# A change to a kernel

A Trainium2 kernel in raw Bass. Each change is traced through the code before it is run; then its result is given, and at the end why.

## The inputs

From the reference program:

~~~python
D_MODEL = 1024
BATCH = 1
SEQ = 256
DEPTH = 2
HEAD_DIM = 64
HEADS_PER_GROUP = 8
DILATION_GROUPS = ((128, 1), (512, 4), (2048, 16))
N_GROUPS = len(DILATION_GROUPS)
N_ATTN_HEADS = N_GROUPS * HEADS_PER_GROUP
QKV_WIDTH = N_ATTN_HEADS * HEAD_DIM
ATTN_OUT = HEADS_PER_GROUP * HEAD_DIM
CONV_WIDTH = D_MODEL
CONV_K = 3
D_FF = ((8 * D_MODEL // 3) + 127) // 128 * 128
IN_WIDTH = 3 * QKV_WIDTH + 3 * CONV_WIDTH + 2 * D_MODEL
NUM_BUCKETS = 32
MAX_DISTANCE = 2048
BLOCK = 128
N_SUB = 3
EPS = 1e-6
NEG_INF = -1e30
MLSTM_INNER = 2 * D_MODEL
MLSTM_HEADS = 4
MLSTM_HEAD_DIM = MLSTM_INNER // MLSTM_HEADS
MLSTM_CONV = 4
QKV_BLOCK = 4
MLSTM_CHUNK = 128
S5_GROUP = 16
S5_GROUPS = D_MODEL // S5_GROUP
S5_STATE = 64
S5_CHUNK = 128
DT_MIN = 0.001
DT_MAX = 0.1
D_FF_2 = 2816
N_EXPERTS = 8
TOP_K = 2
N_EVEN = (DEPTH + 1) // 2
N_ODD = DEPTH // 2
DEEPNORM_ALPHA = (2 * DEPTH) ** 0.25
DEEPNORM_BETA = (8 * DEPTH) ** -0.25
LN_EPS = 1e-5
_drawn_inputs = setup_inputs
def setup_inputs(seed=0):
    out = dict(first_inputs(seed))
    for name, value in second_inputs(seed + 1).items():
        if name != "x":
            out[name + "_2"] = value
    return out
def setup_inputs(seed=0):
    import zlib
    import numpy as np
    out = dict(_drawn_inputs(seed))
    spreads = {}
    factors = {'ada_b_2': 3.736,
     'ln_mix_g_2': 3.49,
     'ln_mix_b_2': 3.45,
     'ln_ffn_g_2': 3.708,
     'ln_ffn_b_2': 3.578,
     'mlstm_conv_b_2': 8.0,
     'mlstm_norm_w_2': 8.0,
     'mlstm_skip_2': 8.0,
     's5_lambda_re_2': 64.0,
     's5_lambda_im_2': 64.0,
     's5_b_re_2': 64.0,
     's5_b_im_2': 62.944,
     's5_c_re_2': 41.848,
     's5_c_im_2': 59.536,
     's5_log_dt_2': 60.096,
     's5_b_glu_2': 8.0}
    for name, (base, spread) in spreads.items():
        noise = np.random.default_rng([zlib.crc32(name.encode()), seed]).standard_normal(out[name].shape)
        drawn = base * np.exp(spread * noise) if base else spread * noise
        out[name] = __import__('jax').numpy.asarray(drawn.astype(out[name].dtype))
    for name, factor in factors.items():
        out[name] = (out[name] * factor).astype(out[name].dtype)
    return out
~~~

## The kernel

This version passes the check below. Parts that the changes do not touch are left out, as marked.

~~~python
from contextlib import ExitStack
import numpy as np
import concourse.bass as bass
from concourse import mybir
F32 = mybir.dt.float32
U32 = mybir.dt.uint32
I32 = mybir.dt.int32
ALU = mybir.AluOpType
ACT = mybir.ActivationFunctionType
AX = mybir.AxisListType.X
P = 128
D = 1024
S = 256
DEPTH = 2
DT = D // P
TT = S // P
# ... lines 17 to 25 left out
MT = 16
# ... lines 27 to 52 left out
class Linear:
    def __init__(self, chunks, groups, width, source, adas=0, head=0, order=None, fast=None, odd=0, **also):
        self.chunks, self.groups, self.width, self.source = chunks, groups, width, source
        self.adas, self.also, self.head = adas, also, head
        self.full, self.free = [0] * BANKS, [0] * BANKS
        self.at = []
        self.fast, self.fasts, self.odd = fast, 0 if fast is None else chunks - fast, odd
        self.pairs, self.depth = groups // 2, width // P // groups // 2
        for j in range(chunks):
            row = []
            if fast is not None and j >= fast:
                for b, many in zip(TRIOS[(j - fast) % len(TRIOS)], (3, 2, 1)):
# ... lines 65 to 78 left out
        self.order = [("main", 0)] * head + [(kind, n) for j in range(max(chunks, adas))
                                             for kind, n, many in (("ada", j, adas), ("main", j + head, chunks)) if n < many]
        if order:
            seen = {"main": 0, "ada": 0}
            self.order = []
            for c in order:
                kind = "main" if c == "m" else "ada"
                self.order.append((kind, seen[kind]))
                seen[kind] += 1
        self.main_at = {n: pos for pos, (kind, n) in enumerate(self.order) if kind == "main"}
        both = bool(chunks and adas)
        self.rounds = (min(chunks - head, adas) if both else max(chunks, adas)) // SLOTS if fast is None else 0
        self.step = 2 if both else 1
    def counts(self):
        c = {"chunk": self.chunks + self.adas, "of " + self.source: self.chunks, **self.also}
# ... lines 94 to 101 left out
class Rounds:
    def __init__(self, rounds, chunks, depth, source):
        self.rounds, self.depth, self.source = rounds, depth, source
        self.edges = [depth * sum(chunks[:c]) * P for c in range(len(chunks) + 1)]
        self.per_full, self.per_free = [0] * LIN, [0] * LIN
        self.at, n = [], 0
        for groups in chunks:
# ... lines 109 to 129 left out
class Made:
    def __init__(self, chunks):
        self.chunks = chunks
    def counts(self):
        return {"chunk": self.chunks, "free0": 4, "full0": 4, "free2": 4, "full2": 4}
# ... lines 135 to 142 left out
def stages():
    up_rms = lambda src, order: Linear(11, 4, 32 * P, src, order.count("a"), 1, order, 1, biased=2,
                                       token_sums=4, silu=10, mid=10, mid_sums=11)
    down = lambda src: Linear(4, 2, 44 * P, src)
    down_fast = lambda src: Linear(4, 2, 44 * P, src, 2, 0, "mamamm", 0, 1, x_tile=DT)
# ... lines 148 to 152 left out
    prologue = {
        "load_x": with_(uses(b0=1, b1=1, b2=1, b3=1), cond_in=16, cond_set=1, x_tile=DT),
        "bias_rows": uses(b4=1),
        "ada0": Linear(0, 4, 32 * P, "none", adas=4),
    }
    layer = {
        "norm0": norm, "up0": up_rms("up", "mmmammammammamm"), "down0": down_fast("down"),
        "norm1": norm,
        "qk": Linear(6, 4, 32 * P, "w_qk", 2, 1, "mmammamm", 1, biased=4, token_sums=4),
        "v": Linear(3, 4, 32 * P, "w_v", 2, 0, "mamam", 0),
        "logits0": logits,
        "ccch": Linear(4, 4, 32 * P, "w_ccch", 2, 0, "mamamm", 0, 1, u_set=4),
        "logits1": logits,
        "cb": Linear(2, 4, 32 * P, "w_cb"),
        "logits2": with_(logits, maxima=1),
        "gate_a": Linear(2, 4, 32 * P, "w_gates", 2), "mix0": mix,
        "gate_b": Linear(2, 4, 32 * P, "w_gates", gate_c=1), "mix1": mix,
        "weigh": with_(uses(b4=1), weighted=1), "mix2": with_(mix, **uses(b6=1, b7=1)),
        "conv_out": Linear(2, 4, 32 * P, "w_conv_out"),
        "combine": with_(uses(b4=1, b5=1), shares=2, mixed=MIX),
        "attn_out": Linear(1, 8, 32 * P, "w_attn_out", merged=DT),
        "wo": Linear(2, 4, 32 * P, "w_o"), "cond": {"cond_in": 16, "cond_set": 1},
        "norm2": norm, "up2": up_rms("up", "mmmmmammmammm"), "down2": down_fast("down"),
    }
# ... lines 177 to 183 stand in the diff
        "gates": with_(uses(b4=1), gate_rows=1, gate_size=1, gate_logs=1, rows=1),
        "vtok": Linear(1, 8, 16 * P, "m_v_again"),
        "rows_t": with_(uses(b4=1, b5=1, b6=1), floor=1, decays=1),
        "scores": uses(b0=1, b1=1, b2=1, b3=1),
        "numer": with_(uses(b0=2, b1=2, b2=2, b3=2, b7=1), mvar=MH, mroot=MH, mscale=MH),
        "h_t": with_(uses(b4=2, b5=2, b6=2, b7=2), mh=MT),
        "m_out": Linear(4, 2, 32 * P, "m_out", 3, order="mamamam"), "ln0": ln_fused,
        "up3": Linear(11, 4, 32 * P, "up_3", 11, order="ma" * 11, fast=1, token_sums=4, silu=10, mid=10), "down3": down("down_3"),
# ... lines 192 to 196 left out
        "glu": Linear(4, 4, 32 * P, "glu"), "ln2": with_(ln_fused, x_last=1),
        "router": with_(uses(b4=3, b5=1), top=1, ratio=1, gate=1, picked=1),
# ... lines 199 to 227 left out
        self.name, self.what, self.rep = name, plan.stage[name], rep
        self.base, self.period = plan.base[name], plan.period[name]
    def of(self, signal, k=0, i=0, per=0):
        n = self.base.get(signal, 0) + k
        for reg, step in ((self.rep, self.period.get(signal, 0)), (i, per)):
            if isinstance(reg, int):
                n = n + reg * step
            elif step:
                n = reg * step + n
        return n
# ... lines 238 to 248 left out
def walk(p, loop, main=None, ada=None):
# ... lines 250 to 252 left out
    for pos, (kind, n) in enumerate(lin.order):
        if pos in looped:
            if pos == lin.head:
                for i in loop(lin.rounds):
                    for q, (kind, n) in enumerate(lin.order[pos:pos + span]):
# ... lines 258 to 266 left out
def at(i, step, k):
    return i * step + k if not isinstance(i, int) else i * step + k
# ... lines 269 to 275 left out
    def count(self, but=0):
# ... lines 277 to 302 left out
def build(nc, dram, out, periods):
    plan = Plan()
    with ExitStack() as ctx:
# ... lines 306 to 313 left out
        work = sb("work", [P, 112 * S])
# ... lines 315 to 343 left out
        class Fast:
            def __init__(self, sums_at, stride, tokens_at, parts_at, both_at=0, both_stride=4 * S):
                self.sums_at, self.stride, self.parts_at, self.both_at = sums_at, stride, parts_at, both_at
                self.tokens_at, self.both_stride = tokens_at, both_stride
            def weight_sum(self, lin, parity, q):
                n = lin.pairs * lin.depth * P
                c = self.sums_at + parity * self.stride + q * n
                return work[:, c:c + n]
            def token_sum(self, depth, q):
                c = self.tokens_at + q * depth * P
                return work[:, c:c + depth * P].rearrange("p (k s) -> p k s", s=P)
            def parts(self, pairs, parity):
                c = self.parts_at + parity * 4 * pairs * P
                return work[:, c:c + 4 * pairs * P].rearrange("p (n g s) -> p n g s", n=4, g=pairs)
            def both(self, parity):
                c = self.both_at + parity * self.both_stride
                return work[:, c:c + 4 * S].rearrange("p (g t s) -> p g t s", g=2, t=2)
# ... lines 361 to 366 stand in the diff
                w = ring[:, slot, 0:lin.width].rearrange("p (b i n c) -> p b i n c", b=2, i=4, n=2)
                return w[:, 0, :, 0, :], w[:, 1, :, 0, :], w[:, 0, :, 1, :], w[:, 1, :, 1, :]
            if lin.groups == 4:
                w = ring[:, slot, 0:lin.width].rearrange("p (m b c) -> p m b c", m=4, b=2)
                return w[:, 0:2, 0, :], w[:, 0:2, 1, :], w[:, 2:4, 0, :], w[:, 2:4, 1, :]
            w = ring[:, slot, 0:lin.width].rearrange("p (m i b c) -> p m i b c", m=2, b=2, c=P)
# ... lines 373 to 400 left out
        xm, zs, xc = tiles(0, MT), tiles(16, MT), tiles(32, MT)
# ... lines 402 to 455 left out
        signal = {k: sem(k.replace(" ", "_")) for k in sorted(plan.total)
                  if k != "chunk" and not k.startswith("of ")}
        bank_free = [signal[f"free{b}"] for b in range(BANKS)]
# ... lines 459 to 472 left out
        dve_done = sem("dve_done")
        pool_done = sem("pool_done")
        block = ctx.enter_context(nc.Block())
        def place(name, rep=0):
            return Place(plan, name, rep)
        def reads(p, b, k=0, i=0, per=0):
            return p.of(f"free{b}", k + 1, i, per)
        def products(p, b, k=0, i=0, per=0):
            return p.of(f"full{b}", k + 1, i, per)
        def last_ada(p):
            return p.slot(p.what.order.index(("ada", p.what.adas - 1)))
        def group_end(p, j, m, i, where):
            if m == p.what.groups - 1:
                return chunk_done[where[0]], where[1] + 2
            b, k, _ = p.what.at[j][m]
            return bank_full[b], products(p, b, k, i, 0 if isinstance(i, int) else p.what.per_full[b])
        def round_end(p, c, m, i, after=0):
            n, b, k, _ = p.what.at[c][m]
# ... lines 491 to 498 left out
        def _(sp):
# ... lines 500 to 551 left out
        def _(pe):
# ... lines 553 to 575 left out
            def fast_chunk(p, j, where, area, block, sums_set=None, block_set=None):
                lin, n = p.what, j - p.what.fast
                slot = chunk_landed(where)
                (x_b, _, x_free), (y_b, _, y_free), (z_b, _, z_free) = lin.at[j]
# ... lines 580 to 597 left out
                pe.wait_ge(bank_free[x_b], reads(p, x_b, x_free))
                product(lin, x_b, tile_of(0, 0), first_block(0), True).then_inc(bank_full[x_b], 1)
# ... lines 600 to 604 left out
                product(lin, x_b, sum_of(1), tokens(1), False).then_inc(bank_full[x_b], 1)
# ... lines 606 to 610 left out
                product(lin, x_b, tile_of(1, 0), tokens(2), False).then_inc(bank_full[x_b], 1)
# ... lines 612 to 616 left out
                product(lin, x_b, tile_of(1, 1), tokens(3), False).then_inc(chunk_done[slot], 1)
            def linear(p, moving, ready=None, after=None, reads_k=None, rms_of=None, between=None, fast=None):
                lin = p.what
                depth = lin.width // P // lin.groups
                def chunk(j, i, where):
                    if lin.fast is not None and j >= lin.fast:
                        fast_chunk(p, j, where, *fast)
                        return
                    slot = chunk_landed(where)
                    for m in range(lin.groups):
                        b, _, k_free = lin.at[j][m]
                        pe.wait_ge(bank_free[b], reads(p, b, k_free, i, 0 if isinstance(i, int) else lin.per_free[b]))
                        if rms_of and j < lin.head:
                            for k in range(DT):
                                if m == 0:
                                    pe.wait_ge(signal["raw"], rms_of.of("raw", k + 1))
                                mm = pe.matmul(psum[:, b * 512:b * 512 + S + 1],
                                               ring[:, slot, (m * DT + k) * P:(m * DT + k + 1) * P], raw[:, k, :],
                                               start=(k == 0), stop=(k == DT - 1))
                            close(mm, p, j, m, slot)
                            if m == 0:
                                norm(rms_of)
                            continue
                        for k in range(depth):
                            if ready and j == lin.head and m == 0:
                                pe.wait_ge(signal["h"], ready.of("h", k + 1))
                            if reads_k and j == 0 and m == 0:
                                pe.wait_ge(*reads_k(k))
                            w = ring[:, slot, (m * depth + k) * P:(m * depth + k + 1) * P]
                            mm = pe.matmul(half(b), w, moving(k, j * lin.groups + m),
                                           start=(k == 0), stop=(k == depth - 1))
                        close(mm, p, j, m, slot)
                        if between and (j, m) in between:
                            between[j, m]()
                    if after and j in after:
                        after[j]()
                walk(p, loop, chunk)
# ... lines 654 to 659 left out
            def idle_products(p, many):
                pe.wait_ge(bank_free[7], reads(p, 7))
                for _ in range(many):
# ... lines 663 to 692 left out
            def ffn(up, down, area, ready=None, after=None, rms_of=None):
                first = up.what.fast
                mid_set = lambda n: (signal["mid"], up.of("mid", max(n - first, 0) + 1))
                linear(up, lambda k, n: h[:, k, :], ready, rms_of=rms_of,
                       fast=(area, h_block, lambda k: (signal["token_sums"], up.of("token_sums", k)),
                             (lambda k, i: (signal["h"], ready.of("h", 4 * k + i + 1))) if ready else None))
                linear(down, lambda k, n: mid[:, k, :], after=after,
                       reads_k=(lambda k: mid_set(k // 2)) if down.what.fast is None else None,
                       fast=(downs, lambda k, t: lambda i: mid[:, 2 * i + k, half_of_tokens[t]],
                             lambda k: (signal["mid_sums"], up.of("mid_sums", up.what.also["mid_sums"])),
                             lambda k, i: mid_set(i)))
            h_block = lambda k, t: lambda i: h[:, 4 * k + i, half_of_tokens[t]]
            def logits(p, g):
                for pair in range(HG // 2):
                    f = g * HG // 2 + pair
                    heads = [(LIN + n % LIN, slice(n % 2 * HD, n % 2 * HD + HD)) for n in (2 * pair, 2 * pair + 1)]
                    for b, _ in heads:
# ... lines 710 to 770 left out
            with pe.Fori(0, DEPTH) as l:
                on = lambda name: place(name, l)
                ffn(on("up0"), on("down0"), ups, on("norm0"), rms_of=on("norm0"))
                linear(on("qk"), lambda k, n: h[:, k, :], on("norm1"), rms_of=on("norm1"),
                       fast=(mixer, h_block, lambda k: (signal["token_sums"], on("qk").of("token_sums", k)),
                             lambda k, i: (signal["h"], on("norm1").of("h", 4 * k + i + 1))))
                linear(on("v"), None, fast=(mixer, h_block))
# ... lines 778 to 780 left out
                linear(on("ccch"), None, fast=(mixer, h_block))
                logits(on("logits1"), 1)
                linear(on("cb"), lambda k, n: h[:, k, :])
                logits(on("logits2"), 2)
                linear(on("gate_a"), lambda k, n: h[:, k, :])
                mix(on("mix0"), 0, on("logits0"))
                linear(on("gate_b"), lambda k, n: h[:, k, :])
                mix(on("mix1"), 1, on("logits1"))
                weigh(on("weigh"))
                mix(on("mix2"), 2, on("logits2"))
                linear(on("conv_out"), lambda k, n: conv_t[:, k, :],
                       between={(0, 0): lambda: spread(on("combine"), on("weigh"))})
                linear(on("attn_out"), lambda k, n: o_t[:, k, :],
                       reads_k=lambda k: (signal["mixed"], on("combine").of("mixed", k + 1)))
# ... lines 795 to 801 stand in the diff
            linear(place("k"), lambda k, n: xc[:, n, :])
            linear(place("vT"), lambda k, n: xm[:, n, :])
            p = place("gates")
            pe.wait_ge(mgate_in, 48)
            pe.wait_ge(bank_free[4], reads(p, 4))
            for b in range(LIN):
                pe.wait_ge(bank_free[b], reads(place("vT"), b))
# ... lines 809 to 825 left out
            for t in range(TT):
                for b in range(LIN):
                    m = t * LIN + b
                    pe.wait_ge(bank_free[b], reads(p, b, t))
                    for n in range(4):
                        f = 4 * b + n
                        mm = pe.matmul(bank(b)[:, n * P:(n + 1) * P], xm[:, f, t * P:(t + 1) * P],
# ... lines 833 to 908 left out
            linear(place("m_out"), lambda k, n: mh[:, k, :], reads_k=lambda k: (signal["mh"], place("h_t").of("mh", k + 1)))
# ... lines 910 to 998 left out
            linear(place("glu"), lambda k, n: h[:, k, :],
# ... lines 1000 to 1045 left out
            def up_rounds(p, gp, width):
                lin = p.what
                columns = ((0, P // 2), (P // 2, P)) if width <= NARROW else ((0, P),)
                with pe.Fori(0, lin.rounds) as i:
                    for c, members in enumerate(lin.at):
                        slot = chunk_landed(p.slot(c, i))
                        for m, (n, b, _, k_free) in enumerate(members):
# ... lines 1053 to 1065 left out
            def expert(e, width):
# ... lines 1067 to 1088 left out
                for b in range(LIN):
                    if b not in [bank_of for _, bank_of, _, _ in late] or b < lists:
                        pe.wait_ge(bank_free[b], reads(p, b))
                for side in range(2):
                    for part, (first, last) in enumerate(zip(down.edges, down.edges[1:])):
                        slot = chunk_landed(p.slot(side * down.parts + part))
                        if side == 0 and part == down.parts - 1:
                            for _, b, _, _ in late:
# ... lines 1097 to 1135 left out
        def _(act):
            steps = Steps(act, periods["act"])
            def evacuate(p, mine, do, dst=None):
                lin = p.what
                def chunk(j, i, where):
                    if lin.fast is not None and j >= lin.fast:
                        return
                    if j < lin.head:
                        for m in range(4):
                            b, _, k = lin.at[j][m]
                            act.wait_ge(bank_free[b], reads(p, b, k) + 1)
                            act.activation(dst[:, m, :], dst[:, m, :], ACT.Identity, bias=cols[:, m:m + 1])\
                                .then_inc(signal["biased"], 1)
                        return
                    for m in mine:
                        b, _, k = lin.at[j][m]
                        act.wait_ge(*group_end(p, j, m, i, where))
                        do(j, m, i, half(b)).then_inc(bank_free[b], 1)
                walk(p, loop_on(act), chunk)
            def parts_out(p, j, area, spent, between=None):
                lin, n = p.what, j - p.what.fast
                (x_b, x_full, _), (y_b, y_full, _), _ = lin.at[j]
                parts = area.parts(lin.pairs, (j + lin.odd) % 2)
                x_now, y_now = (two_columns(bank(b), lin.pairs) for b in (x_b, y_b))
                if spent:
                    act.wait_ge(*spent)
                act.wait_ge(bank_full[x_b], products(p, x_b, x_full))
                act.activation(parts[:, 0], x_now, ACT.Copy).then_inc(signal["copies"], 1)
                act.wait_ge(bank_full[x_b], products(p, x_b, x_full + 1))
                act.activation(parts[:, 1], x_now, ACT.Copy).then_inc(signal["copies"], 1)
                if between:
                    between()
                act.wait_ge(bank_full[y_b], products(p, y_b, y_full))
                act.activation(parts[:, 3], y_now, ACT.Copy).then_inc(signal["copies"], 1)
                act.wait_ge(bank_full[x_b], products(p, x_b, x_full + 2))
                act.activation(parts[:, 2], x_now, ACT.Copy).then_inc(signal["copies"], 1)
            def corner_out(p, j, out):
                x_b = p.what.at[j][0][0]
                slot, use = main_slot(p, j)
                act.wait_ge(chunk_done[slot], use + 2)
                act.activation(out, two_columns(bank(x_b), 2), ACT.Copy).then_inc(bank_free[x_b], 1)
            def twice_before(p, j, prev=None):
                if j - 2 >= p.what.fast:
                    return added(p, j - 2)
                return added(prev, prev.what.chunks - 2 + j) if prev else None
            def added(p, j):
                b, _, k = p.what.at[j][1]
                return bank_free[b], reads(p, b, k) + 1
            def gated_fast(p, buf, area):
                lin = p.what
                def silu(j):
                    x_b, _, k = lin.at[j][0]
                    act.wait_ge(*added(p, j))
                    act.wait_ge(bank_free[x_b], reads(p, x_b, k) + 1)
                    gates = area.both(j % 2)[:, 0]
                    act.activation(gates, gates, ACT.Silu).then_inc(signal["silu"], 1)
                def chunk(j, i, where):
                    if j < lin.fast:
                        gated_chunk(p, ACT.Silu, buf, j, i, where)
                        return
                    n = j - lin.fast
                    parts_out(p, j, area, twice_before(p, j))
# ... lines 1198 to 1201 left out
                    corner_out(p, j, area.both(j % 2)[:, :, 1, 0:P])
                walk(p, loop_on(act), chunk)
                silu(lin.chunks - 1)
# ... lines 1205 to 1210 left out
            def down_fast(p, up, after):
# ... lines 1212 to 1214 left out
                for j in range(p.what.chunks):
                    spent = twice_before(p, j, up) if j < 2 else (signal["x_tile"], p.of("x_tile", 2 * j - 2))
                    parts_out(p, j, downs, spent, (lambda: squares(j)) if j else None)
            def gated_chunk(p, func, buf, j, i, where):
                lin = p.what
                for m in (0, 2):
                    b, _, k = lin.at[j][m]
                    if j < lin.head:
                        act.wait_ge(bank_free[b], reads(p, b, k) + 1)
                        act.activation(buf[:, m // 2, :], buf[:, m // 2, :], func, bias=cols[:, m:m + 1])\
                            .then_inc(signal["biased"], 1)
# ... lines 1226 to 1229 left out
            def gated(p, func, buf, bias_col=None):
                lin = p.what
                def chunk(j, i, where):
                    for m in (0, 2):
                        b, _, k = lin.at[j][m]
                        if j < lin.head:
                            act.wait_ge(bank_free[b], reads(p, b, k) + 1)
                            act.activation(buf[:, m // 2, :], buf[:, m // 2, :], func, bias=cols[:, m:m + 1])\
                                .then_inc(signal["biased"], 1)
# ... lines 1239 to 1246 left out
            def norm(p, squared=0):
# ... lines 1248 to 1250 left out
                if p.name == "final_norm":
# ... lines 1252 to 1280 left out
            def mix(p):
                for n in range(1, HG, 2):
                    b = n % LIN
                    act.wait_ge(bank_full[b], products(p, b, n // LIN))
                    act.activation(prob_t[:, n, :], bank(b)[:, 0:3 * P], ACT.Copy).then_inc(bank_free[b], 1)
# ... lines 1286 to 1292 left out
            for l in steps.loop("layer", DEPTH):
# ... lines 1294 to 1299 left out
                evacuate(p, (0, 2), lambda j, m, i, ps: act.activation(qk[:, 4 * j + m, :], ps, ACT.Copy), qk)
                for j in range(p.what.fast, p.what.chunks):
                    parts_out(p, j, mixer, twice_before(p, j))
                    corner_out(p, j, qk[:, 4 * j + 2:4 * j + 4, 0:P])
                p = on("v")
                for j in range(p.what.chunks):
                    parts_out(p, j, mixer, twice_before(p, j, on("qk")))
                    corner_out(p, j, vtok[:, 0, j * 512 + S:(j + 1) * 512].rearrange("p (g s) -> p g s", g=2))
                p = on("ccch")
                for j in range(p.what.chunks):
                    parts_out(p, j, mixer, twice_before(p, j, on("v")))
                    if j > 1:
                        act.wait_ge(signal["u_set"], p.of("u_set", j - 1))
                    corner_out(p, j, mixer.both((j + 1) % 2)[:, :, 1, 0:P])
# ... lines 1314 to 1319 left out
                evacuate(on("gate_b"), range(4), lambda j, m, i, ps:
                         act.activation(sig_a[:, 4 * j + m, :], ps, ACT.Sigmoid))
# ... lines 1322 to 1324 left out
                for b in (4, 5):
                    act.wait_ge(bank_full[b], products(p, b))
                    act.activation(share[:, 2 * (b - 4):2 * (b - 4) + 2, :], bank(b), ACT.Copy).then_inc(signal["shares"], 1)
                for b in (4, 5):
                    act.wait_ge(signal["shares"], p.of("shares", b - 3))
                    act.sem_inc(bank_free[b], 1)
                p = on("cond")
                act.wait_ge(signal["cond_in"], p.of("cond_in", 16))
                act.activation(cond[:, :], cond[:, :], ACT.Silu).then_inc(signal["cond_set"], 1)
                norm(on("norm2"))
# ... lines 1335 to 1342 stand in the diff
                    act.wait_ge(signal["conv"], p.of("conv", f + 1))
                    e = act.activation(xc[:, f, :], xc[:, f, :], ACT.Silu, bias=vcol("mlstm_conv_b_2", f))
                    if f == MT - 1:
                        e.then_inc(signal["xc"], 1)
            p = place("z")
            for j in range(4):
                for m in range(4):
                    b = p.what.at[j][m][0]
                    act.wait_ge(*group_end(p, j, m, 0, p.slot(p.what.order.index(("main", j)))))
# ... lines 1352 to 1356 left out
            for name, dst in (("q", mq), ("k", mk), ("vT", mvt)):
                evacuate(place(name), range(0, 16, 2), lambda j, m, i, ps:
                         act.activation(dst[:, m, :], ps, ACT.Copy))
            p = place("gates")
            act.wait_ge(bank_full[4], products(p, 4))
            for k, lo in ((4, 64), (5, 96), (6, 32)):
                e = act.activation(row(k), psum[lo:lo + MH, 4 * 512:4 * 512 + S], ACT.Copy)
# ... lines 1364 to 1369 left out
            for t in range(TT):
                for b in (0, 2):
                    act.wait_ge(*group_end(p, 0, t * LIN + b, 0, p.slot(0)))
                    act.activation(mv[:, t, b * 512:(b + 1) * 512], bank(b), ACT.Copy).then_inc(bank_free[b], 1)
# ... lines 1374 to 1411 left out
            def magnitudes():
                slot, use = place("down3").slot(place("down3").what.chunks - 1)
                act.wait_ge(chunk_done[slot], use + 2)
                act.activation(mags, s5s[:, 24, :].unsqueeze(2).to_broadcast([P, ST, NB]), ACT.Copy)\
                    .then_inc(signal["s5_waves"], 1)
            def kernels_in():
# ... lines 1418 to 1421 left out
                act.activation(lags, ones[:, 0:1].to_broadcast([P, ST * P]), ACT.Copy, scale=0.0).then_inc(act_done, steps.one())
# ... lines 1423 to 1425 left out
                for b in (4, 7):
                    act.wait_ge(bank_full[b], products(kp, b))
                    first = 16 if b == 7 else 0
                    for j in range(SB):
                        for q in range(4):
                            e = act.activation(lags[32 * j:32 * j + 32, first + q:first + 16:4, 32 * j:P],
                                               bank(b)[32 * q:32 * q + 32, :].rearrange("p (f c) -> p f c", f=4)[:, :, 0:P - 32 * j],
                                               ACT.Copy)
# ... lines 1434 to 1436 left out
            def inputs_in(g):
# ... lines 1438 to 1442 left out
                act.activation(ring[:, slot, (g % 4) * 1024:(g % 4 + 1) * 1024], psum[:, b * 512:b * 512 + 1024],
                               ACT.Copy).then_inc(bank_free[b], 1)
# ... lines 1445 to 1454 left out
            for half_of in range(2):
                f = slice(4 * half_of, 4 * half_of + 4)
                act.wait_ge(signal["h"], place("ln1").of("h", 4 * half_of + 4))
                for j, q in us_act[half_of]:
                    act.activation(us[32 * j:32 * j + 32, f, q, :], by_step[32 * q:32 * q + 32, f, :, j],
                                   ACT.Copy).then_inc(signal["us_act"], 1)
# ... lines 1461 to 1474 left out
            for part, i in gelu_moves[:6]:
                act.activation(*gelu_move(part, i), ACT.Copy).then_inc(act_done, steps.one())
# ... lines 1477 to 1480 left out
            for j in range(4):
                for m in (0, 2):
                    b, _, k = p.what.at[j][m]
# ... lines 1484 to 1490 left out
            act.wait_ge(signal["top"], p.of("top", 1))
            act.activation(small[:, 128:130], small[:, 128:130], ACT.Exp).then_inc(signal["ratio"], 1)
            p = place("tokens")
            for b in range(LIN):
                act.wait_ge(bank_full[b], products(p, b))
                act.activation(h_tok[:, b // 2, (b % 2) * 512:(b % 2 + 1) * 512], bank(b), ACT.Copy).then_inc(bank_free[b], 1)
            for e in steps.loop("expert", NE):
                p = place("gather", e)
                for f in range(0, DT, 2):
                    b = LIN + f % LIN
                    act.wait_ge(bank_full[b], products(p, b, f // LIN))
                    act.activation(h[:, f, :], half(b), ACT.Copy).then_inc(bank_free[b], 1)
                p = place("upE", e)
                lin = p.what
                with act.Fori(0, lin.rounds // 2) as i:
                    for c, members in enumerate(lin.at):
                        for m, (n, b, _, k) in enumerate(members):
# ... lines 1508 to 1510 left out
                for side in range(2):
                    slot, use = p.slot((side + 1) * p.what.parts - 1)
                    act.wait_ge(chunk_done[slot], use + 2)
                    act.activation(y_pos[:, 1, side * 512:(side + 1) * 512], bank(2 * side + 1),
                                   ACT.Copy).then_inc(bank_free[2 * side + 1], 1)
            layer_norm(place("ln3"))
            p = place("store")
            for b in (1, 3):
                act.wait_ge(bank_full[b], products(p, b))
                act.activation(y_tok[:, b // 2, (b % 2) * 512:(b % 2 + 1) * 512], bank(b), ACT.Copy)\
                    .then_inc(y_set_act, 1)
        @block.vector
        def _(dve):
# ... lines 1524 to 1526 left out
            def loop(p):
                return lambda times: steps.loop(f"{p.name} chunks", times)
            def ada_sums(p, first=0):
                def chunk(n, i, where):
                    slot, use = where
                    dve.wait_ge(chunk_in[slot], use * 16 + 16)
                    for m in range(4):
                        c = first + 4 * n + m
                        col = ada_acc[:, c:c + 1] if isinstance(i, int) else ada_acc[:, bass.ds(i * 12 + c, 1)]
                        w = ring[:, slot, m * D:(m + 1) * D]
                        e = dve.scalar_tensor_tensor(w, w, 1.0, cond[:, :], ALU.mult, ALU.mult, accum_out=col)
                        if m < 3:
                            e.then_inc(dve_done, steps.one())
                    e.then_inc(chunk_done[slot], 1)
                return chunk
# ... lines 1542 to 1554 left out
            def evacuated(p, mine, do, dst=None, normalise=None, first_sums=None, other_sums=None):
                lin = p.what
                def chunk(j, i, where):
                    if j < lin.head:
                        for m in range(4):
                            raw_out(p, m, dst[:, m, :]).then_inc(bank_free[lin.at[j][m][0]], 1)
                            if m == 0:
                                normalise()
                            elif m == 2 and first_sums:
                                first_sums()
                        if other_sums:
                            other_sums()
                        return
                    for m in mine:
                        dve.wait_ge(*group_end(p, j, m, i, where))
                        do(j, m, i, half(lin.at[j][m][0])).then_inc(bank_free[lin.at[j][m][0]], 1)
                return chunk
            def evacuate(p, mine, do, sums=None, dst=None, normalise=None):
                walk(p, loop(p), evacuated(p, mine, do, dst, normalise), sums)
            def gated_chunk(p, buf, dst, j, i, where, normalise=None, first_sums=None, other_sums=None):
                lin = p.what
                if j < lin.head:
                    for m in range(4):
# ... lines 1578 to 1587 left out
                        dve.wait_ge(signal["biased"], p.of("biased", m // 2 + 1))
# ... lines 1589 to 1593 left out
                for m in (1, 3):
                    b, _, k = lin.at[j][m]
# ... lines 1596 to 1607 left out
            def first_two_sums(p, j, where, area, before=None):
                n, (slot, use) = j - p.what.fast, where
# ... lines 1610 to 1616 left out
            def other_two_sums(p, j, where, area):
                n, (slot, use) = j - p.what.fast, where
# ... lines 1619 to 1628 left out
            def first_token_sums(p, np, area):
                b11, b12, b21, b22, t1, t2, t3, t4 = token_operands(area)
                dve.wait_ge(signal["h"], np.of("h", DT))
                dve.tensor_tensor(t1, b12, b11, ALU.subtract).then_inc(signal["token_sums"], 1)
                dve.wait_ge(signal["token_sums"], p.of("token_sums", 1))
                dve.tensor_tensor(t2, b22, t1, ALU.subtract).then_inc(signal["token_sums"], 1)
            def other_token_sums(p, np, area):
                b11, b12, b21, b22, t1, t2, t3, t4 = token_operands(area)
                dve.tensor_tensor(t3, b22, b12, ALU.subtract).then_inc(signal["token_sums"], 1)
                dve.wait_ge(signal["token_sums"], p.of("token_sums", 2))
                dve.tensor_tensor(t4, b21, t2, ALU.subtract).then_inc(signal["token_sums"], 1)
            def token_sums(p, np, area):
# ... lines 1641 to 1652 left out
            def first_quadrant(p, j, area, pairs, out11=None):
                lin, n = p.what, j - p.what.fast
                z_b, z_full, _ = lin.at[j][2]
                parts = area.parts(pairs, (j + lin.odd) % 2)
                dve.wait_ge(signal["copies"], p.of("copies", 4 * n + 1))
                dve.wait_ge(bank_full[z_b], products(p, z_b, z_full))
                dve.tensor_tensor(parts[:, 0] if out11 is None else out11, parts[:, 0], two_columns(bank(z_b), pairs),
                                  ALU.add).then_inc(bank_free[z_b], 1)
            def quadrants(p, j, area, out12, out22):
                lin, n = p.what, j - p.what.fast
                _, (y_b, y_full, _), _ = lin.at[j]
                parts = area.parts(2, (j + lin.odd) % 2)
                dve.wait_ge(signal["copies"], p.of("copies", 4 * n + 4))
                dve.tensor_tensor(out22, parts[:, 2], parts[:, 3], ALU.add).then_inc(dve_done, steps.one())
                dve.wait_ge(bank_full[y_b], products(p, y_b, y_full + 1))
                dve.tensor_tensor(out12, parts[:, 1], two_columns(bank(y_b), 2), ALU.add).then_inc(bank_free[y_b], 1)
            def both_quadrants(p, j, area):
                both = area.both((j + p.what.odd) % 2)
                quadrants(p, j, area, both[:, :, 0, P:S], both[:, :, 1, P:S])
            def both_first(p, area):
                return lambda j: first_quadrant(p, j, area, 2, area.both((j + p.what.odd) % 2)[:, :, 0, 0:P])
            def first_weight_sums(p, area, prev):
                weight_sums(p, 0, main_slot(p, 0), area, main_slot(prev, prev.what.chunks - 2))
            def fast_stage(p, area, corner, chunk_end, sums=None, plain=None, np=None, prev=None, then=None):
                lin = p.what
                def twice_before(j):
                    if j - 2 >= lin.fast:
                        return main_slot(p, j - 2)
                    return main_slot(prev, prev.what.chunks - 2 + j) if prev else None
                for pos, (kind, j) in enumerate(lin.order):
                    if kind == "ada":
                        sums(j, 0, p.slot(pos))
                    elif j < lin.head:
                        def first_sums():
                            first_token_sums(p, np, area)
                            first_two_sums(p, 1, main_slot(p, 1), area)
                        def other_sums():
                            other_two_sums(p, 1, main_slot(p, 1), area)
                            other_token_sums(p, np, area)
                        plain(j, 0, p.slot(pos), first_sums, other_sums)
                    elif j == lin.fast - 1:
                        token_sums(p, np, area)
                    elif j > lin.head or not lin.head:
                        if j > lin.fast:
                            corner(j - 1)
                        if j or not prev:
                            weight_sums(p, j, p.slot(pos), area, twice_before(j))
                        if j > lin.fast:
                            chunk_end(j - 1)
                        elif j:
                            plain(j - 1, 0, main_slot(p, j - 1))
                corner(lin.chunks - 1)
                if then:
                    then()
                chunk_end(lin.chunks - 1)
            def gated_fast(p, buf, dst, np, area, sums=None, normalise=None, down=None):
                lin = p.what
                def gate_up(j):
                    n, both = j - lin.fast, area.both(j % 2)
# ... lines 1712 to 1721 left out
                def corner(j):
                    if j > lin.fast + 1:
                        dve.wait_ge(signal["mid"], p.of("mid", j - 1 - lin.fast))
# ... lines 1725 to 1729 left out
                fast_stage(p, area, corner, chunk_end, sums, plain, np,
                           then=(lambda: first_weight_sums(down, downs, p)) if down else None)
                gate_up(lin.chunks - 1)
            def down_fast(p, up, scale, after, sums, before_last):
                lin = p.what
                def chunk_end(j):
                    (x_b, _, x_free), (y_b, y_full, y_free), (z_b, z_full, z_free) = lin.at[j]
                    parts = downs.parts(1, (j + lin.odd) % 2)
                    f = 2 * j
                    if j == lin.chunks - 1:
# ... lines 1740 to 1759 left out
                    dve.scalar_tensor_tensor(x[:, f + 1, 0:P], bank(x_b)[:, 0:P], scale[:, f + 1:f + 2], x[:, f + 1, 0:P],
# ... lines 1761 to 1765 left out
                    dve.sem_inc(bank_free[x_b], 1)
                fast_stage(p, downs, lambda j: first_quadrant(p, j, downs, 1), chunk_end, sums, prev=up)
# ... lines 1768 to 1783 left out
            def add_to_x(p, scale, after):
                for j in range(p.what.chunks):
# ... lines 1786 to 1979 left out
            walk(p, loop(p), None, ada_sums(p))
# ... lines 1981 to 1985 left out
            for l in steps.loop("layer", DEPTH):
# ... lines 1987 to 1992 left out
                gated_fast(on("up0"), act2, mid, on("norm0"), ups, ada_sums(on("up0")), norm_mod(on("norm0")), on("down0"))
# ... lines 1994 to 1999 left out
                down_fast(on("down0"), on("up0"), gate_cols, on("norm1"), ada_sums(on("down0")), shift_1)
                def qk_end(j):
                    top, bottom = qk[:, 4 * j:4 * j + 2, :], qk[:, 4 * j + 2:4 * j + 4, :]
                    quadrants(on("qk"), j, mixer, top[:, :, P:S], bottom[:, :, P:S])
                fast_stage(on("qk"), mixer,
                           lambda j: first_quadrant(on("qk"), j, mixer, 2, qk[:, 4 * j:4 * j + 2, 0:P]), qk_end, ada_sums(on("qk")),
                           lambda j, i, where, *sums_between: evacuated(on("qk"), (1, 3), None, qk, norm_mod(on("norm1")),
                                                                        *sums_between)(j, i, where),
# ... lines 2008 to 2011 left out
                def v_end(j):
                    quadrants(on("v"), j, mixer, v_part(j, 1, 0), v_part(j, 1, 1))
                fast_stage(on("v"), mixer, lambda j: first_quadrant(on("v"), j, mixer, 2, v_part(j, 0, 0)), v_end, ada_sums(on("v"), 8), prev=on("qk"),
                           then=lambda: first_weight_sums(on("ccch"), mixer, on("v")))
                logits(on("logits0"), 0)
                def conv_input(j):
                    (x_b, _, x_free), (y_b, _, y_free), _ = on("ccch").what.at[j]
                    both = mixer.both((j + 1) % 2)
                    dve.wait_ge(bank_free[x_b], reads(on("ccch"), x_b, x_free) + 1)
# ... lines 2021 to 2030 left out
                fast_stage(on("ccch"), mixer, ccch_corner, ccch_end, ada_sums(on("ccch"), 16), prev=on("v"))
# ... lines 2032 to 2037 left out
                sums = ada_sums(gp)
# ... lines 2039 to 2083 left out
                gated_fast(on("up2"), act2, mid, on("norm2"), ups, ada_sums(on("up2")), norm_mod(on("norm2")), on("down2"))
# ... lines 2085 to 2088 left out
                    prepare_shift()
                down_fast(on("down2"), on("up2"), gate_cols, place("norm0", at(l, 1, 1)), ada_sums(on("down2")), shift_3)
            p = place("final_norm")
            x_complete(p)
            take_second(place("mod3"), 0, 2 * DT)
            mean_square(p, 5, EPS)
            def normalise_x():
# ... lines 2096 to 2103 stand in the diff
            for part in range(4):
                tiles_of = range(4 * part, 4 * part + 4)
                for f in tiles_of:
                    dve.tensor_scalar(xc[:, f, :], xm[:, f, :], vcol("mlstm_conv_w_2", (MC - 1) * MT + f),
                                      None, ALU.mult).then_inc(dve_done, steps.one())
                dve.wait_ge(dve_done, steps.count())
                for lag in range(1, MC):
                    for f in tiles_of:
                        e = dve.scalar_tensor_tensor(xc[:, f, lag:S], xm[:, f, 0:S - lag],
# ... lines 2113 to 2120 left out
                if part % 2:
                    p = place("z")
                    n = part // 2
                    ada_sums(p)(n, 0, p.slot(p.what.order.index(("ada", n))))
            for name, dst in (("q", mq), ("k", mk), ("vT", mvt)):
                evacuate(place(name), range(1, 16, 2), lambda j, m, i, ps: dve.tensor_copy(dst[:, m, :], ps))
# ... lines 2127 to 2248 left out
            walk(p, loop(p), add_chunk(p, mod1[:, 2 * DT:3 * DT], place("ln0")), ada_sums(p, DT))
# ... lines 2250 to 2257 left out
            gated_fast(place("up3"), act2, mid, place("ln0"), ups_3, ada_sums(place("up3"), 4))
# ... lines 2259 to 2443 left out
            for j in range(4):
                for m in (0, 2):
                    b, _, k = p.what.at[j][m]
# ... lines 2447 to 2465 left out
            top = small[:, 96:112].rearrange("p (t n) -> p t n", t=TT)
# ... lines 2467 to 2474 left out
            for t in range(TT):
                dve.max(top[:, t, :], lg[:, t, :]).then_inc(dve_done, steps.one())
            dve.wait_ge(dve_done, steps.count())
            for t in range(TT):
                dve.max_index(index8[:, t, :], top[:, t, :], lg[:, t, :]).then_inc(dve_done, steps.one())
            dve.wait_ge(dve_done, steps.count())
            dve.tensor_copy(idx, index8[:, :, :]).then_inc(dve_done, steps.one())
            dve.tensor_tensor(small[:, 128:130], top[:, :, 1], top[:, :, 0], ALU.subtract).then_inc(signal["top"], 1)
# ... lines 2483 to 2575 left out
        def _(pool):
# ... lines 2577 to 2701 left out
        "m_xm": by_tile(a["mlstm_w_in_2"][0][:, 0:MT * P], 4),
        "m_z": by_tile(a["mlstm_w_in_2"][0][:, MT * P:], 4),
# ... lines 2704 to 2743 left out
~~~

## The check

Each version is built for the chip and then run in the instruction-level simulator with its race detector on. The run must end, and the outputs must be finite and agree with the reference within bounds. A version can fail by a data race, a semaphore race, a deadlock, NaN or inf, wrong values, a read of memory that it has not written, or a refusal by the build. The simulator fills memory that was never written with NaN and refuses most reads of bytes that still belong to an earlier tile.

## Change 1, to the kernel above

~~~diff
--- before.py
+++ after.py
@@ -177,7 +177,7 @@
     second = {
         "final_norm": with_(norm, scaled=0, h=0),
         "mod3": {"h": DT},
-        "xm": Linear(4, 4, 32 * P, "m_xm", 4, 1, biased=4), "z": Linear(4, 4, 32 * P, "m_z", 2, order="mmamma"),
+        "xm": Linear(4, 4, 32 * P, "m_xm", 4, 1, "mmamaama", 1, biased=4, token_sums=4), "z": Linear(4, 4, 32 * P, "m_z", 2, order="mmamma"),
         "mconv": {"conv": MT, "xc": 1},
         "q": Linear(1, 16, 16 * P, "m_q"), "k": Linear(1, 16, 16 * P, "m_k"),
         "vT": Linear(1, 16, 16 * P, "m_v"),
@@ -361,6 +361,7 @@
         ups = Fast(69 * S, 33 * P, 24 * S, 102 * S, 54 * S)
         downs = Fast(69 * S, 33 * P, 32 * S, 102 * S, 54 * S)
         mixer = Fast(48 * S, 40 * S, 80 * S, 60 * S, 68 * S, 32 * S)
+        second_xm = Fast(72 * S, 12 * S, 96 * S, 104 * S)
         ups_3 = Fast(64 * S, 24 * P, 32 * S, 88 * S, 54 * S)
         def weight_blocks(lin, slot):
             if lin.source == "w_v":
@@ -795,7 +796,9 @@
                 linear(on("wo"), lambda k, n: merged[:, k, :],
                        reads_k=lambda k: (signal["merged"], on("attn_out").of("merged", k + 1)))
                 ffn(on("up2"), on("down2"), ups, on("norm2"), rms_of=on("norm2"))
-            linear(place("xm"), lambda k, n: h[:, k, :], place("mod3"), rms_of=place("final_norm"))
+            linear(place("xm"), lambda k, n: h[:, k, :], place("mod3"), rms_of=place("final_norm"),
+                   fast=(second_xm, h_block, lambda k: (signal["token_sums"], place("xm").of("token_sums", k)),
+                         lambda k, i: (signal["h"], place("mod3").of("h", 4 * k + i + 1))))
             linear(place("z"), lambda k, n: h[:, k, :])
             pe.wait_ge(signal["xc"], place("mconv").of("xc", 1))
             linear(place("q"), lambda k, n: xc[:, n, :])
@@ -1335,8 +1338,11 @@
                 gated_fast(on("up2"), act2, ups)
                 down_fast(on("down2"), on("up2"), place("norm0", at(l, 1, 1)))
             norm(place("final_norm"), DT - 2)
-            evacuate(place("xm"), (0, 2), lambda j, m, i, ps:
-                     act.activation(xm[:, at(i, 12, 4 * j + m), :], ps, ACT.Copy), xm)
+            p = place("xm")
+            evacuate(p, (0, 2), None, xm)
+            for j in range(p.what.fast, p.what.chunks):
+                parts_out(p, j, second_xm, twice_before(p, j))
+                corner_out(p, j, xm[:, 4 * j + 2:4 * j + 4, 0:P])
             def conv_out_act(part):
                 p = place("mconv")
                 for f in range(4 * part, 4 * part + 4):
@@ -2096,8 +2102,17 @@
                 norm(p, x, vcol("final_g", 0, DT))
                 modulate(0, DT)
             rest = VEC["ada_b_2"] + 2 * DT
-            evacuate(place("xm"), (1, 3), lambda j, m, i, ps:
-                     dve.tensor_copy(xm[:, at(i, 12, 4 * j + m), :], ps), ada_sums(place("xm")), xm, normalise_x)
+            def xm_end(j):
+                top, bottom = xm[:, 4 * j:4 * j + 2, :], xm[:, 4 * j + 2:4 * j + 4, :]
+                quadrants(place("xm"), j, second_xm, top[:, :, P:S], bottom[:, :, P:S])
+            fast_stage(place("xm"), second_xm,
+                       lambda j: first_quadrant(place("xm"), j, second_xm, 2, xm[:, 4 * j:4 * j + 2, 0:P]), xm_end,
+                       ada_sums(place("xm")),
+                       lambda j, i, where, *sums_between: evacuated(place("xm"), (1, 3), None, xm, normalise_x,
+                                                                    *sums_between)(j, i, where),
+                       place("mod3"))
+            x_b, _, x_free = place("xm").what.at[3][0]
+            dve.wait_ge(bank_free[x_b], reads(place("xm"), x_b, x_free) + 1)
             ada_next(place("xm"), (mod_next[:, 2 * DT:4 * DT], vec[:, rest:rest + 2 * DT], 2 * DT))
             take_second(place("z"), 2 * DT, 4 * DT)
             scale_x()
~~~

### Trace

1. The hunks in order.
 a. The plan: `xm` takes order `"mmamaama"`, `fast=1`, `token_sums=4`. It keeps 4 main and 4 ada chunks.
 b. `second_xm = Fast(72 * S, 12 * S, 96 * S, 104 * S)`, an area in `work`.
 c. PE: `linear(place("xm"))` gains the fast tuple.
 d. ACT: the plain evacuation becomes biases only, followed by `parts_out` and `corner_out` into `xm`.
 e. DVE: `fast_stage` replaces `evacuate`, and a wait on `bank_free[x_b]` for chunk 3 is added.

2. Order and counts. The string has m at positions 0, 1, 3, 6 and a at 2, 4, 5, 7, so 4 of each, matching `chunks=4` and `adas=4`. `ada_sums` gives columns `4 * n + m`, 0 to 15, which are the `2 * DT` = 16 columns that `ada_next` handles. `rounds` becomes 0 because `fast` is set, so every walk is unrolled and no register index is needed. This closes.

3. Weight layout. For 4 groups, `weight_blocks` uses `(m b c)` with m=4, b=2, so c = 4096/8 = 512. The plain path indexes `(m * depth + k) * P` with depth 8, putting k 0..3 in b=0 and k 4..7 in b=1. `m_xm` is built by `by_tile(..., 4)` and already fed the plain path with that indexing, so its blocks are the right ones.

4. Does the area fit, and do its parts overlap? `pairs` = 2 and `depth` = 32//4//2 = 4, so one sum is 1024 columns = 4S. A stride of 12S holds three sums. A Winograd scheme has four sums, so is 12S too small? The `ups_3` area has the same shape with stride `24 * P` = 12S: 64S + 2*12S = 88S, exactly its parts. For `downs` a sum is 11*128 = 5.5S and its stride 33P = 16.5S, again three. The placement of a fourth sum is in left-out lines, but these constants agree on three stored. Hence the sums occupy 72S..96S, four token sums of 2S occupy 96S..104S, and two parities of 4S parts occupy 104S..112S. `work` is `[P, 112 * S]`: the end is exact and nothing overlaps. `both` is never called here.

5. Older tenants. The down2 sums lie in 69S..102S and its parts, at one pair, in 102S..106S. The new first DVE writes come inside the head chunk, after `normalise_x`. DVE has by then consumed down2's products, so the PE reads of the old sums are over. ACT writes parts parity 1 (108S..112S) for j=1 and parity 0 (104S..108S) for j=2, with `spent` None. Could DVE still read the old 104S..106S? ACT waits for `bank_full` of an xm product, PE reaches it only after `h` and `token_sums` from DVE, and DVE raises these after the normalisation that follows its down2 work. That chain orders it. Other allocations in 72S..112S during xm are in left-out lines; the printed names of this phase are `xm`, `zs`, `xc` at 0..48S.

6. DVE trips. Position 0, j=0 < head: `plain` evacuates into `xm`, calls `normalise_x` after m=0, the first sums after m=2, and the other sums at the end. Its lambda passes `*sums_between` to the matching parameters. Position 1, j=1: `j > lin.head` is false, and its sums are already made. Position 3, j=2: `corner(1)`, `weight_sums` with no earlier slot (`prev` is None and 0 < fast), `chunk_end(1)`. Position 6, j=3: `corner(2)`, sums after `main_slot(p, 1)`, `chunk_end(2)`. At the end, `corner(3)` and `chunk_end(3)`. All three fast chunks are finished.

7. Signals for `h`. `final_norm` has `h=0`, and `mod3` owns `h: DT`. The token sums wait `np.of("h", DT)` with `np` = `place("mod3")`, and PE's `block_set` uses the same place with `4 * k + i + 1`, reaching 8. The old PE call already used mod3's `h`, so a producer exists. `token_sums` counts 4, and the two printed helpers raise it four times. The base values agree.

8. ACT trips. `evacuate` with `do=None` handles j=0 by the four bias activations and returns for j >= 1, so None is never called. j=1 and j=2 have no earlier parts in this area. At j=3 `twice_before` gives `added(p, 1)`, the y bank's free raised by the last DVE instruction reading parity 1. That increment is after the `out22` read in the same queue, and the DVE is strict FIFO. The parity reuse closes.

9. Result quadrants. For each j, DVE writes `top[0:P]`, `top[P:S]` and `bottom[P:S]`; ACT writes `xm[:, 4 * j + 2:4 * j + 4, 0:P]`. All four are covered without overlap. Tile 4j+3 is at most 15, inside MT. PSUM reads are on ACT and DVE, each DVE add having one PSUM operand, within the Trainium skill's PSUM page. No partition steps occur.

10. Can it deadlock? DVE at position 3 waits for chunk 1's products. PE's chunk 1 waits on sums already made, on banks that DVE frees in the head chunk and on ACT's copies, and ACT's copies wait only on PE. At j=3 ACT waits for `chunk_end(1)`, which DVE issues before position 6. The adas wait only for loads, whose slots are freed by earlier PE or DVE work. The final DVE wait needs ACT's `corner_out` of chunk 3, which needs PE's last product and parts, none behind that wait. `fast_chunk`'s middle lines are left out. The cycle suspicion closes on the printed lines.

11. Reading `xm` in the convolution. DVE reads tiles 0..15, some written by ACT. The added wait `reads(...) + 1` is the value after ACT's free increment, the form used in `conv_input`. ACT runs in order, so chunk 3's corner is behind the biases and corners 1 and 2. DVE's own `out12` of chunk 3 lands in tiles 12 and 13, read only in part 3, after several `dve_done` waits. Both are ordered.

12. Weighing. No fault follows from the printed lines. The riskiest new access is the convolution's read of ACT's bottom-left quadrants, closed by `dve.wait_ge(bank_free[x_b], ...)`. The residual risk is an unprinted tenant of 72S..112S or an unprinted loader order. The forecast is that the run ends with matching values.

Verdict before the run: it passes the check (chance of passing: 80 in 100).

### Result

The version passed the check. It also gave the right result on a Trainium2 chip.

## Why change 1 passed

A near version failed with a data race:

~~~text
RaceCondition: Single-core race (core 0)
READ(work) without proper synchronization with prior op WRITE(work) which is Activation instruction #715, but this READ is only synchronized with Activation instructions through #714.
Prior Instruction I-10763 : ACT Activation wait:S[chunk_done1]>=53 out=[dt.float32@work_set+3584:[[28672, 128], [256, 2], [1, 128]]] in=[dt.float32@psum_set+3072:[[4096, 128], [1, 256]], 0, 1, 0] func=ActivationFunctionType.Copy  update:S[free6]++1
[cut]
~~~

From that version to this one:

~~~diff
--- before.py
+++ after.py
@@ -2112,4 +2112,6 @@
                                                                     *sums_between)(j, i, where),
                        place("mod3"))
+            x_b, _, x_free = place("xm").what.at[3][0]
+            dve.wait_ge(bank_free[x_b], reads(place("xm"), x_b, x_free) + 1)
             ada_next(place("xm"), (mod_next[:, 2 * DT:4 * DT], vec[:, rest:rest + 2 * DT], 2 * DT))
             take_second(place("z"), 2 * DT, 4 * DT)
~~~

The place most easily broken is the convolution's read of `xm`. The change gives ACT the lower-left quadrant of each fast chunk, `corner_out(p, j, xm[:, 4 * j + 2:4 * j + 4, 0:P])`, and DVE the other three. DVE's last wait on ACT inside chunk 3 is `copies` at `4 * n + 4`, which covers the parts copies; `corner_out` comes after them.

The near version lacked the two lines at the end. Its message names ACT #715, writing `work` at offset 3584 = 14 * 256, two tiles of 128 columns, from PSUM offset 3072 = bank 6: `xm[:, 14:16, 0:P]` of chunk 3. The reader was ordered only through #714, likely the last parts copy. The reader itself is not printed; it is likely the DVE `tensor_scalar` on `xm`.

`dve.wait_ge(bank_free[x_b], reads(place("xm"), x_b, x_free) + 1)` waits for the increment that #715 carries, `update:S[free6]++1`. ACT is strict FIFO by the Trainium skill's PSUM page, so chunk 3's corner stands behind the earlier corners. The rule comes from the code and the message: the increment that a reader waits for must cover the producer's write, and one from an earlier instruction on that engine does not.

The trace in hindsight. The forecast was right. Step 11 decided it: it singled out the convolution's read of ACT's quadrants and closed it with the added wait, which is exactly what the near version's race shows to be needed. One clause of step 9 is false: not each DVE add has a PSUM operand, since the `out22` add takes `parts[:, 2]` and `parts[:, 3]`, both in `work`; the limit is at most one, so the step's conclusion stands. Recounted: sums of 2 * 4 * 128 = 1024 columns, three per 12S stride, 72S to 96S, token sums to 104S, parts to 112S; order positions 0, 1, 3 and 6 for main chunks.

Step 4's count of three stored sums was inferred from other areas, with the writing lines left out; steps 5 and 10 also leaned on left-out lines (other tenants of the area, the middle of `fast_chunk`). The passing run settles these doubts for this version.

To carry over. When an output is split between two engines, check that the reading engine waits for the other engine's last write into that output, and not only for the earlier copies that feed its own share.
